# A change to a kernel

A Trainium2 kernel in raw Bass. Each change is traced through the code before it is run; then its result is given, and at the end why.

## The inputs

From the reference program:

~~~python
D_MODEL = 1024
BATCH = 1
SEQ = 512
DEPTH = 4
CTX_LEN = 256
GRID_W = 64
N_MIXERS = 3
WIDTH = D_MODEL
POOL_WINDOWS = (2, 4, 8, 16)
N_POOL_GROUPS = 4
POOL_GROUP = WIDTH // N_POOL_GROUPS
HEAD_DIM = 64
N_HEADS = WIDTH // HEAD_DIM
WIN_ROWS_MAX = 8
WIN_COLS = 16
CONV_WIDTH = 3
EPS = 1e-6
N_POOL_LAYERS = (DEPTH + 2) // 3
N_NA_LAYERS = (DEPTH + 1) // 3
N_CONV_LAYERS = DEPTH // 3
DEPTH_2 = 2
AXIS_DIM = HEAD_DIM // 2
ATTN_WIDTH = D_MODEL // 2
N_Q_HEADS = ATTN_WIDTH // HEAD_DIM
N_KV_HEADS = N_Q_HEADS // 4
KV_WIDTH = N_KV_HEADS * HEAD_DIM
FOURIER_WIDTH = D_MODEL // 4
FOURIER_GROUP = 64
N_FOURIER_GROUPS = FOURIER_WIDTH // FOURIER_GROUP
GMLP_WIDTH = D_MODEL // 4
GMLP_HEAD = 64
N_GMLP_HEADS = GMLP_WIDTH // GMLP_HEAD
CHUNK = 128
Q_BLOCK = 128
MIX_WIDTH = ATTN_WIDTH + FOURIER_WIDTH + GMLP_WIDTH
IN_WIDTH = ATTN_WIDTH + 2 * KV_WIDTH + FOURIER_WIDTH + 2 * GMLP_WIDTH
D_FF = 4 * D_MODEL
ROPE_THETA = 10000.0
_drawn_inputs = setup_inputs
def setup_inputs(seed=0):
    out = dict(first_inputs(seed))
    for name, value in second_inputs(seed + 1).items():
        if name != "x":
            out[name + "_2"] = value
    return out
def setup_inputs(seed=0):
    import zlib
    import numpy as np
    out = dict(_drawn_inputs(seed))
    spreads = {}
    factors = {'ctx': 2.821,
     'norm_g': 4.098,
     'ada_b': 3.607,
     'na_rpb': 8.0,
     'conv_db': 8.0,
     'final_g': 2.781,
     'ctx_2': 5.621,
     'norm1_g_2': 8.0,
     'norm2_g_2': 4.55,
     'q_norm_g_2': 8.0,
     'k_norm_g_2': 8.0,
     'gmlp_v_g_2': 8.0,
     'b_spatial_2': 8.0}
    for name, (base, spread) in spreads.items():
        noise = np.random.default_rng([zlib.crc32(name.encode()), seed]).standard_normal(out[name].shape)
        drawn = base * np.exp(spread * noise) if base else spread * noise
        out[name] = __import__('jax').numpy.asarray(drawn.astype(out[name].dtype))
    for name, factor in factors.items():
        out[name] = (out[name] * factor).astype(out[name].dtype)
    return out
~~~

## The kernel

This version passes the check below. Parts that the changes do not touch are left out, as marked.

~~~python
from contextlib import ExitStack
import numpy as np
from concourse import mybir
P = 128
D = 1024
KT = D // P
TX, TC = 512, 256
TT = TX + TC
NT = TT // P
EPS = 1e-6
F32 = mybir.dt.float32
F32R = mybir.dt.float32r
ALU = mybir.AluOpType
ACT = mybir.ActivationFunctionType
AX = mybir.AxisListType
GRID_W, ROWS, WIN = 64, 8, 16
NDR = 2 * 8 - 1
NDC = 2 * WIN - 1
NHEADS_NA = 16
PADL = 8
UX, UC = 0, TX + 2 * PADL
UW = TX + TC + 4 * PADL
WINDOWS = (2, 4, 8, 16)
MASKED = -1e30
NA_CHUNKS = ((4, 5, 0, 1), (4, 5, 0, 1, 2), (4, 5, 2, 3, 1), (4, 5, 2, 3))
NA_PLACE = ((0, 1, 4, 5), (0, 1, 2, 4, 5), (4, 5, 1, 2, 3), (4, 5, 2, 3))
NA_BIAS_W = 5 * P
N_SECT = 24
DMA_SCRATCH = 2048
GELU_C = 0.7978845608028654
GELU_A = 0.044715
SECT0 = [0, 3, 6, 9, 12, 18]
CTX_SECT = {0, 1, 2, 3, 4} | set(range(12, 18)) | {18, 19}
class Step:
    def __init__(self, kind, T=None, m=None, src=None, ev=None, part=None, pair=None, grp=None, layer=None, sect=None,
                 nxT=0, k=None, g=None, c=None, x0=None, what=None, half=None, qt=None, st=None, eb=None, nk=None,
                 first=False, na=False, col=None, tile=None, q0=None, n0=None, nn=None, in_end=None, has_turn=False, late=False,
                 after=()):
        self.kind, self.T, self.m, self.src, self.ev, self.part, self.pair = kind, T, m, src, ev, part, pair
        self.grp, self.layer, self.sect, self.nxT, self.k, self.g, self.c = grp, layer, sect, nxT, k, g, c
        self.x0, self.what, self.half, self.qt, self.st, self.eb, self.nk = x0, what, half, qt, st, eb, nk
        self.first, self.na, self.col, self.tile, self.q0, self.n0, self.nn = first, na, col, tile, q0, n0, nn
        self.in_end, self.has_turn, self.after, self.late = in_end, has_turn, list(after), late
        self.turn, self.w, self.ada = None, None, []
        self.pt, self.reader, self.scores, self.trans, self.of, self.in_turn = 0, self, None, None, None, False
        self.partner, self.joined, self.back, self.fill = None, False, None, 0
        self.idle = 0
        self.swap, self.swapped = False, False
        self.buf, self.behind_pool = 0, None
        self.tok, self.twin, self.split, self.prepares, self.rounds = None, None, None, None, None
        self.temps = None
        self.begun, self.tiles, self.units, self.inputs = False, (), (), ()
        self.own, self.inline, self.inside = False, False, {}
        self.both, self.twice = False, False
        self.behind = None
        self.rest_at, self.rests = None, []
        self.aside = False
def parts_of(s):
    if s.tok is not None:
        return [(int(s.tok[0] >= TX), *s.tok)]
    return [(0, 0, TX)] if s.T == TX else [(0, 0, TX), (1, TX, TC)]
HALVES = {TX: ((0, TC), (TC, TC)), TT: ((0, TX), (TX, TC))}
def scale_at(lo):
    return TX if lo == TC else lo
ACT_ONLY, DVE_ONLY = {"u", "v", "cg", "sk", "sq", "sf"}, {"cv", "cb"}
def ends_in(s):
    if s.kind in ("upart", "early", "scores", "trans", "pvmm", "back", "cond_rows"):
        return None
    if s.kind in ("gtrans", "four1") or (s.kind == "adape" and s.sect == 0) or (s.kind == "unit" and s.ev in ACT_ONLY):
        return "act"
    return "dve"
def plan():
    steps = []
    ada_queue = [(s, k) for s in range(N_SECT) for k in range(KT)]
    results = []
    def add(kind, **a):
        s = Step(kind, **a)
        s.i = len(steps)
        steps.append(s)
        return s
# ... lines 81 to 95 left out
    def half_unit(src, ev, T, part, m=0, **a):
        return add("unit" if part else "upart", src=src, ev=ev, T=T, m=m, part=part, has_turn=True, **a)
    def full(src, ev, T, m=0, after=(), chunks=1, **a):
        s = add("unit", src=src, ev=ev, T=T, m=m, part=None, has_turn=True, **a)
        s.after = list(after)
        if ev == "xupd" and m == KT - 1:
            owed[0] += 1
            chunks = 0
        with_ada(s, chunks)
        if ev == "xupd" and a["nxT"]:
            add("xsum", T=T, m=m)
        return s
# ... lines 108 to 111 left out
    def first_norm(T, sect):
        st = add("nstat", T=T, g=0, sect=sect)
        back = add("back", T=T)
        st.after, back.after = [steps[st.i - 1]], [st]
        st.inline = back.inline = True
# ... lines 117 to 121 left out
        back.reader, tiles[0].back = tiles[-1], back
        add("cond_rows", k=0)
        return tiles
    def updated_norm(src, T, after, sect_u, g, sect, late=False):
        for m in range(KT - 3):
            full(src, "xupd", T, m, after=after if m == 0 else (), sect=sect_u, nxT=T, late=late and m == 0)
        at = {}
        def part(m, tok):
            at[m, tok] = s = add("unit", src=src, ev="xupd", T=T, m=m, sect=sect_u, nxT=T, has_turn=True)
            s.tok, s.twin = tok, at.get((m, a))
            if tok is a:
                s.twin = None
                if m < KT - 1:
                    with_ada(s)
                else:
                    owed[0] += 1
            at[m, tok, "sum"] = x = add("xsum", T=T, m=m)
            x.tok = tok
        def stat(tok):
            s = add("nstat", T=T, g=g, sect=sect)
            s.tok, s.after = tok, [at[KT - 1, tok, "sum"]]
            return s
        def spread(tok, st):
            s = add("back", T=T)
            s.tok, s.after = tok, [st]
            return s
        def tiles_of(tok, back, ks):
            for k in ks:
                tiles[tok].append(add("ntile", T=T, k=k, g=g, sect=sect))
                tiles[tok][-1].tok, tiles[tok][-1].back = tok, back
            back.reader = tiles[tok][-1]
# ... lines 153 to 160 left out
        st = stat(a)
        st.rounds = st.prepares = at[KT - 3, b]
        back = spread(a, st)
# ... lines 164 to 175 left out
        back.inline = st_b.inline = back_b.inline = True
        return (a, tiles[a]), (b, tiles[b]), {3: [st_b], 6: [back_b]}
    def norm(T, g, sect):
        assert not ada_queue or ada_queue[0][0] > sect + 1
        add("gain", g=g, T=T, sect=sect)
        add("nstat", T=T, g=g, sect=sect)
        back = add("back", T=T, g=g)
        tiles = [add("ntile", T=T, k=k, g=g, sect=sect) for k in range(KT)]
        back.reader, tiles[0].back = tiles[-1], back
        return tiles
    def join(u, v, split=None):
        u.partner, v.joined = v, True
        if split is not None:
            u.split, u.inside = split[0:2], split[2]
# ... lines 190 to 205 left out
        end = us[-1].i
        gate_end = [s for s in steps[end:] if s.kind == "unit"][-1]
        for half in range(2):
# ... lines 209 to 219 left out
    def first_of_pair(j, e):
        made[e] = full("H", e, TT if e in "kv" else TX, 0, pair=0)
# ... lines 222 to 225 left out
    sc, tr, pv, soft = {}, {}, {}, {}
    def na_scores(n, q, k):
        sc[n] = add("scores", na=True, pair=n // 8, half=n % 8 // 4, qt=n % 4, st=0, eb=n % 2, n0=n, nk=len(NA_CHUNKS[n % 4]))
        sc[n].after = [q, k]
    def na_trans(n):
        tr[n] = add("trans", na=True, eb=n % 2, col=n % 2 * P, nk=len(NA_CHUNKS[n % 4]), qt=n % 4)
        tr[n].after = [soft[n - 1]]
    def na_soft(n):
        soft[n] = add("soft", na=True)
        soft[n].scores, soft[n].trans = sc.get(n + 1), tr.get(n)
        for x in (soft[n].scores, soft[n].trans):
            if x is not None:
                x.reader = soft[n]
    def na_pv(n):
        mm = add("pvmm", nk=NT, has_turn=True, na=True, qt=n % 4)
        mm.after = [soft[n + 1], vt]
        return mm
    def na_pv_out(n, mm):
        pv[n] = mm.reader = add("pv", na=True, pair=n // 8, tile=n // 8, half=n % 8 // 4, q0=n % 4 * P)
        pv[n].of = mm
# ... lines 246 to 250 left out
    vt.after = [made["v"]]
# ... lines 252 to 303 left out
    for L in range(2):
        both = L == 0
        T = TT if both else TX
# ... lines 307 to 330 left out
        sk = full("H", "sk", TT, 0, after=tiles, layer=L, what="sk", chunks=0)
        sk.own = True
# ... lines 333 to 336 left out
        sk.first_tile = first_tile
# ... lines 338 to 360 left out
        def four1():
            if four:
                m, n0 = four.pop(0)
                ab.append(add("four1", m=m, n0=n0, nn=min(4, nts - n0), has_turn=True, in_end=last_in))
        four1()
        hn = add("hnorm", T=last_in.T, what="sgv", m=1, layer=L, st=0)
        hn.after = [last_in]
        gt, gsp = {}, {}
        def gtrans(m):
            gt[m] = add("gtrans", T=T, m=m, has_turn=True)
            gt[m].after = [hn_of["sgv", m]]
        def spgate(m):
            for n0 in range(0, nts, 4):
                add("spgate", T=T, m=m, n0=n0, nn=min(4, nts - n0), layer=L, has_turn=True).after = [gt[m]]
        gtrans(0)
        back = add("back", T=T)
        four1()
        back.reader = hn_of["sgv", 1] = add("gnorm", T=T, m=1, layer=L)
        back.reader.back = back
# ... lines 380 to 387 left out
        for m in range(4):
            for half in range(2):
                for qt in range(4):
                    todo.append((m, half, qt, NT))
        n_full = len(todo)
        for m in range(4 if both else 0):
            for half in range(2):
                todo.append((m, half, 4, 2))
        def group(n):
            return n // 2 if n < n_full else n - n_full // 2
        sc, tr, pv_of, soft = {}, {}, {}, {}
        def s_soft(n):
            soft[n] = add("soft", na=False)
            soft[n].scores, soft[n].trans = sc.get(n + 2), tr.get(n)
            for x in (soft[n].scores, soft[n].trans):
                if x is not None:
                    x.reader = soft[n]
        def s_scores(n):
            if n < len(todo):
                m, half, qt, nk = todo[n]
                sc[n] = add("scores", na=False, pair=m, half=half, qt=qt, st=n % 2, eb=n % 2, nk=nk)
                sc[n].after, sc[n].both = [qk], qt == 4
        def s_pv(n):
            mm = add("pvmm", nk=todo[n][3])
            mm.pt = group(n) % 2
            mm.after = [soft[n + (n < n_full)], vt]
            return mm
        def s_pv_out(n, of):
            m, half, qt, nk = todo[n]
            pv_of[m] = of.reader = add("pv", na=False, pair=m, tile=m, half=half, q0=qt * P)
            pv_of[m].of = of
        mix = []
# ... lines 420 to 486 left out
    fills = [0, 0]
# ... lines 488 to 497 left out
        s.a1, s.d1 = a, d
    return steps, w, results
def build_blocks(nc, A, out):
    steps, n_units, results = plan()
    with ExitStack() as ctx:
        at = [DMA_SCRATCH + 128]
        def sb(name, shape, dt=F32, offset=None):
            size = int(np.prod(shape[1:])) * 4
            if offset is None:
                offset = at[0]
                at[0] += (size + 31) // 32 * 32
            return nc.alloc_sbuf_tensor_at(name, list(shape), dt, offset=offset)
        Xx = sb("x_lat", [P, KT, TX])
        xc_at = at[0]
        Xc = sb("x_ctx", [P, KT, TC])
        BIAS = [sb(f"bias{n}", [P, NA_BIAS_W], F32, xc_at + n * NA_BIAS_W * 4) for n in range(3)]
        h_at = at[0]
        Hh, Hl = sb("h_hi", [P, KT, TT], F32R), sb("h_lo", [P, KT, TT], F32R)
        RAW = sb("w_raw", [P, 2, D])
        Wh, Wl = sb("w_hi", [P, 3, D], F32R), sb("w_lo", [P, 3, D], F32R)
        ADR = sb("ada_raw", [P, 2, D])
        ACC = sb("ada_acc", [P, D])
        CROW = sb("cond_rows", [P, 2, D])
        T = []
        t_at = []
        for n in range(4):
            t_at.append(at[0])
            T.append(sb(f"tmp{n + 1}", [P, UW]))
        T1, T2, T3, T4 = T
        IDN, ONES, BONES, PERM = (sb(n, [P, P]) for n in ("ident", "ones", "head_ones", "rope_swap"))
        CS = sb("dft64", [P, 2 * P])
        MOD = sb("modulation", [P, N_SECT, 2, KT])
        ADAB = sb("ada_bias", [P, N_SECT, KT])
        NG = sb("norm_gains", [P, 9, KT])
        CV, CVT, SC = sb("cond", [P, 4, KT]), sb("cond_tanh", [P, 4, KT]), sb("cond_silu", [P, 4, KT])
        PSC = sb("pool_scale", [P, 2, KT])
        CW = sb("conv_cols", [P, 4, KT])
        HG = sb("head_gains", [P, 2, 4])
        EDGE = sb("pool_edges", [P, 4, 2, PADL])
        GA = sb("gain_cols", [P, 2, KT])
        ST = sb("softmax_stats", [P, 2, 8])
        EPSC, SQT = sb("eps", [P, 1]), sb("sqrt_tmp", [P, 1])
        RMS = sb("rms", [P, 2 * NT])
        ar = at[0]
        def arena(name, shape, dt, off):
            return sb(name, shape, dt, ar + off)
        K1 = 1024
        Dh, Dl = arena("d_hi", [P, KT, TT], F32R, 0), arena("d_lo", [P, KT, TT], F32R, 24 * K1)
        G, U = arena("gate", [P, KT, TT], F32, 48 * K1), arena("u_padded", [P, UW], F32, 72 * K1)
        Oh, Ol = arena("o_hi", [P, KT, TX], F32R, 0), arena("o_lo", [P, KT, TX], F32R, 16 * K1)
        PTh, PTl = [arena("pt_hi0", [P, NT, 256], F32R, 32 * K1)], [arena("pt_lo0", [P, NT, 256], F32R, 38 * K1)]
        Qh, Ql = arena("q_hi", [P, 2, TX], F32R, 44 * K1), arena("q_lo", [P, 2, TX], F32R, 48 * K1)
        Kh, Kl = arena("k_hi", [P, 2, TT], F32R, 52 * K1), arena("k_lo", [P, 2, TT], F32R, 58 * K1)
        Vh, Vl = arena("v_hi", [P, NT, P], F32R, 64 * K1), arena("v_lo", [P, NT, P], F32R, 67 * K1)
        G2 = arena("na_gate", [P, 2, TX], F32, 70 * K1)
        Z = arena("conv_in", [P, TX + 2], F32, 70 * K1)
        SQh, SQl = arena("sq_hi", [P, 4, TT], F32R, 0), arena("sq_lo", [P, 4, TT], F32R, 12 * K1)
        SKh, SKl = arena("sk_hi", [P, TT], F32R, 24 * K1), arena("sk_lo", [P, TT], F32R, 27 * K1)
        F = arena("fourier_in", [P, 2, TT], F32, 44 * K1)
        SU = arena("gmlp_u", [P, 2, TT], F32, 50 * K1)
        GV = arena("gmlp_v", [P, 2, TT], F32, 56 * K1)
        PTh.append(arena("pt_hi1", [P, NT, 256], F32R, 44 * K1))
        PTl.append(arena("pt_lo1", [P, NT, 256], F32R, 50 * K1))
        OWN = [GV[:, n, :] for n in range(2)]
        GT = [x[:, 0:TT].rearrange("p (n f) -> p n f", f=P) for x in (T1, T3)]
        AB = arena("fourier_mid", [P, NT, 2, 256], F32, 32 * K1)
        ROPC, ROPS = arena("rope_cos", [P, TX], F32, 70 * K1), arena("rope_sin", [P, TX], F32, 72 * K1)
        WS, BS = arena("w_spatial", [P, 512], F32, 74 * K1), arena("b_spatial", [P, 2, P], F32, 30 * K1)
        DC = sb("dft_cos", [P, 4, TX], F32, h_at)
        DS = sb("dft_sin", [P, 4, TX], F32, h_at + KT * TT * 4)
        Mh, Ml = arena("m_hi", [P, KT, TT], F32R, 0), arena("m_lo", [P, KT, TT], F32R, 24 * K1)
        EX, PADDED = [T4, T2], [U, T3]
        PVT = arena("pv_tmp", [P, 256], F32, 74 * K1)
        adx_a, adx_b = arena("ada_first_a", [P, 12, D], F32, 0), sb("ada_first_b", [P, 4, D], F32, h_at)
        AROW = arena("ada_rows", [P, 2, D], F32, 48 * K1)
        ADX = [adx_a[:, n] if n < 12 else adx_b[:, n - 12] for n in range(2 * KT)]
        PS = ctx.enter_context(nc.psum_tensor("turns", [P, 2, 1024], F32))
        SP_ = ctx.enter_context(nc.psum_tensor("scores", [P, 2, 1024], F32))
        def sem(name):
            return ctx.enter_context(nc.semaphore(name))
        raw_landed = [sem(f"raw_landed{n}") for n in range(2)]
        w_rounded, w_split = sem("w_rounded"), sem("w_split")
        ada_landed = [sem(f"ada_landed{n}") for n in range(2)]
        ada_done = sem("ada_done")
        crow_in, crow_tanh, crow_made = sem("cond_rows_in"), sem("cond_rows_tanh"), sem("cond_rows_made")
        cond_in = sem("cond_in")
        adx_in = [sem(f"ada_first_in{n}") for n in range(2 * KT)]
        turn_mm = sem("turn_mm")
        score_mm = [sem(f"score_mm{n}") for n in range(2)]
        act_done, dve_done = sem("act_done"), sem("dve_done")
# ... lines 588 to 612 left out
        sk_steps = [s for s in by_kind["unit"] if s.ev == "sk"]
        def segs(t):
            return [(0, TX)] if t == TX else [(0, TX), (TX, TC)]
        def halves_of(s):
            return [(0, 0, TX)] + ([(TC + 4, TX, TC)] if s.T == TT else [])
        def row_at(sect, half):
            n = 2 * sect + half
            return n // 3, 32 * (n % 3)
        def by_cols(ap):
            return ap.rearrange("p (b r c) -> p r b c", b=4, r=ROWS, c=WIN)
        def by_rows(ap):
            return ap.rearrange("p (r b c) -> p r b c", b=4, r=ROWS, c=WIN)
        def blocks(ap, q0):
            return ap.rearrange("p (r b c) -> p b r c", b=4, r=ROWS, c=WIN)[:, q0 // P:q0 // P + 2]
        def paired(ap):
            return ap.rearrange("p (b r c) -> p b r c", b=2, r=ROWS, c=WIN)
        def score_at(qt):
            local = (len(NA_CHUNKS[qt]) - 2) * P
            return (TX - local, TX - local, TX) if qt < 2 else (TX - TC, TX, TX - TC)
        def bank_of(s):
            return SP_[:, 1, :] if s.aside else PS[:, s.turn % 2, :]
        def xseg(lo, m, sz):
            return Xx[:, m, lo:lo + sz] if lo < TX else Xc[:, m, lo - TX:lo - TX + sz]
        block = ctx.enter_context(nc.Block())
        @block.sync
        def _(sp):
            sp.dma_start(CV[:], A["cond"]).then_inc(cond_in, 16)
            sp.dma_start(Xx[:], A["xT"].rearrange("(k p) t -> p k t", p=P)).then_inc(x_in, 16)
            sp.dma_start(Xc[:], A["ctxT"].rearrange("(k p) t -> p k t", p=P)).then_inc(x_in, 16)
            for dst, src in ((ONES, "ones"), (IDN, "ident"), (BONES, "bones"), (PERM, "perm"), (CS, "dft64"), (ADAB, "adab"),
                             (NG, "normg"), (PSC, "psc"), (CW, "cw"), (HG, "hg"), (EDGE, "edge")):
                sp.dma_start(dst[:], A[src]).then_inc(consts_in, 16)
            for n in range(2 * KT):
                if n >= 2 * KT - 2:
                    w = n - 2 * KT + 2
                    sp.dma_start(RAW[:, w, :], A["wpack"][w]).then_inc(raw_landed[w], 16)
                sp.dma_start(ADX[n], A["adapack"][n % 2 * KT + n // 2]).then_inc(adx_in[n], 16)
            for c in range(2):
                sp.dma_start(CROW[:, c, :], A["crow"][c:c + 1, :].broadcast_to((P, D))).then_inc(crow_in, 16)
            for w in range(2, 4):
                sp.wait_ge(w_split, w - 1)
                sp.dma_start(RAW[:, w % 2, :], A["wpack"][w]).then_inc(raw_landed[w % 2], 16)
            chunk = 2 * KT
            for s in steps:
                for _ in s.ada:
                    if chunk >= 2 * KT + 2:
                        sp.wait_ge(ada_done, chunk - 1 - 2 * KT)
                    sp.dma_start(ADR[:, chunk % 2, :], A["adapack"][chunk]).then_inc(ada_landed[chunk % 2], 16)
                    chunk += 1
                if s.kind == "unit" and turn_of_w[s.w] == s.turn and s.w + 4 < n_units:
                    w = s.w + 4
                    sp.wait_ge(w_split, w - 1)
                    sp.dma_start(RAW[:, w % 2, :], A["wpack"][w]).then_inc(raw_landed[w % 2], 16)
                if s.swap:
                    sp.wait_ge(ada_done, chunk - 2 * KT)
                    for c in range(2):
                        sp.dma_start(CROW[:, c, :], A["crow"][2 + c:3 + c, :].broadcast_to((P, D))).then_inc(crow_in, 16)
                if s is na_norm_end:
                    sp.wait_ge(dve_done, s.d1)
                    for n in range(2):
                        sp.dma_start(BIAS[n][:], A["bias"][n]).then_inc(bias_in[n], 16)
                if s.kind == "scores" and s.na and s.n0 + 2 < len(na_scores):
                    n = s.n0 + 2
                    if n >= 3:
                        sp.wait_ge(dve_done, na_scores[n - 3].reader.d1)
                    sp.dma_start(BIAS[n % 3][:], A["bias"][n]).then_inc(bias_in[n % 3], 16)
                if s is first_ctx2:
                    sp.wait_ge(dve_done, na_pv_end.d1)
                    sp.dma_start(Xc[:], A["ctxT_2"].rearrange("(k p) t -> p k t", p=P)).then_inc(ctx2_in, 16)
                if s in sk_steps:
                    L = sk_steps.index(s)
                    sp.wait_ge(dve_done, s.first_tile.d1)
                    sp.dma_start(ROPC[:], A["rope_cos"]).then_inc(sp_in, 16)
                    sp.dma_start(ROPS[:], A["rope_sin"]).then_inc(sp_in, 16)
                    sp.dma_start(WS[:], A["wsp"][L]).then_inc(sp_in, 16)
                    sp.dma_start(BS[:], A["bsp"][L]).then_inc(sp_in, 16)
                if s in four_first:
                    sp.wait_ge(turn_mm, s.in_end.turn + 1)
                    sp.dma_start(DC[:], A["dft_cos"]).then_inc(dft_in, 16)
                    sp.dma_start(DS[:], A["dft_sin"]).then_inc(dft_in, 16)
            for m, s in enumerate(results):
                sp.wait_ge(dve_done, s.d1)
                sp.dma_start(out[m * P:m * P + P, :], Xx[:, m, :]).then_inc(out_done, 16)
            sp.wait_ge(out_done, 16 * KT)
        @block.gpsimd
        def _(pool):
            for s in steps:
                if s in n_scaled:
                    x = s.scores
                    pool.wait_ge(dve_done, s.d1)
                    for j in range(1 + x.both):
                        ex = EX[x.eb][:, j * x.nk * P:(j + 1) * x.nk * P]
                        ins = pool.tensor_scalar(ex, ex, ST[:, x.eb, 6 + j:7 + j], None, ALU.mult)
                    ins.then_inc(ex_scaled, 1)
        @block.tensor
        def _(pe):
            def wait_steps(after):
                a = max([x.a1 for x in after if ends_in(x) == "act"], default=0)
                d = max([x.d1 for x in after if ends_in(x) == "dve"], default=0)
                if a:
                    pe.wait_ge(act_done, a)
                if d:
                    pe.wait_ge(dve_done, d)
            def free_turn(s):
                if s.aside:
                    free_scores(1, s)
                elif s.turn >= 2:
                    x = step_of_turn[s.turn - 2].reader
                    if x in nth_pooled:
                        pe.wait_ge(pool_scaled, nth_pooled[x])
                    else:
                        wait_steps([x])
            last_scores = [None, None]
            def free_scores(b, s):
                if last_scores[b] is not None:
                    wait_steps([last_scores[b].reader])
                last_scores[b] = s
            def keep_warm(n, turn=None):
                if turn is not None:
                    wait_steps([step_of_turn[turn - 2].reader])
                    dst = PS[:, turn % 2, 0:256]
                else:
                    if last_scores[1] is not None:
                        wait_steps([last_scores[1].reader])
                    dst = SP_[:, 1, 0:256]
                for _ in range(n):
                    pe.matmul(dst, ONES[:], CS[:], start=True, stop=True)
            src_of = {"H": (Hh, Hl), "O": (Oh, Ol), "M": (Mh, Ml), "D": (Dh, Dl)}
            def three_pass(dst, wh, wl, xh, xl, parts, first, last):
                for n, (w, x) in enumerate(((wh, xh), (wh, xl), (wl, xh))):
                    for _, lo, sz in parts:
                        ins = pe.matmul(dst[:, lo:lo + sz], w, x[:, lo:lo + sz], start=first and n == 0,
                                        stop=last and n == 2)
                return ins
            def tile(s, k, first, last, parts=None, final=1):
                if len(s.after) == KT:
                    wait_steps(s.after[k:k + 1])
                xh, xl = src_of[s.src]
                col = (s.grp * 2 + k if s.ev == "poolmix" else k) * P
                x = s.m // 2 * 2 + k if s.ev == "poolmix" else k
                ins = three_pass(bank_of(s), Wh[:, s.w % 3, col:col + P], Wl[:, s.w % 3, col:col + P],
                                 xh[:, x, :], xl[:, x, :], parts or parts_of(s), first and s.part != 1, last and s.part != 0)
                if last and final and s.part != 0:
                    ins.then_inc(turn_mm, final)
# ... lines 757 to 795 left out
            def stat_sums(s):
                for n in range(s.T // P) if s.tok is None else range(s.tok[0] // P, sum(s.tok) // P):
                    ins = pe.matmul(SP_[:, 1, n:n + 1], T4[:, n * P:n * P + P], ONES[:, 0:1], start=True, stop=True)
                for n in range(TX // P if s.g == 4 else 0):
                    ins = pe.matmul(SP_[:, 1, 2 * NT + n:2 * NT + n + 1], T3[:, n * P:n * P + P], ONES[:, 0:1], start=True, stop=True)
                ins.then_inc(score_mm[1], 1)
            def scale_back(s):
                for n in range(s.T // P) if s.tok is None else range(s.tok[0] // P, sum(s.tok) // P):
                    c = n * P if s.tok is None else scale_at(s.tok[0]) + n * P - s.tok[0]
                    ins = pe.transpose(SP_[:, 0, c:c + P], (T4 if s.g == 4 else T3)[:, n * P:n * P + P], IDN[:])
                ins.then_inc(score_mm[0], 1)
            def run_inside(u, j):
                for x in u.inside.get(j, ()):
                    head_step(x)
            def norm_step(x):
                wait_steps(x.after)
                if x.kind == "nstat":
                    free_scores(1, x)
                    stat_sums(x)
                else:
                    if x.tok[0] == 0:
                        free_scores(0, x)
                    last_scores[0] = x
                    scale_back(x)
# ... lines 820 to 866 left out
            for s in steps:
# ... lines 868 to 872 left out
                elif s.kind == "adape":
                    if s.joined:
                        continue
                    pe.wait_ge(consts_in, 16 * 11)
                    pe.wait_ge(dve_done, 1)
                    pe.wait_ge(rows_cleared, 1)
                    for k in range(KT):
# ... lines 880 to 897 left out
                elif s.kind == "nstat":
                    if s.tok is None and s.g != 0:
                        keep_warm(8)
                    if s.tok is None:
                        pe.wait_ge(dve_done, s.d0)
                    else:
                        wait_steps(s.after)
                    free_scores(1, s)
                    stat_sums(s)
                elif s.kind == "back":
                    if s.tok is None:
                        pe.wait_ge(dve_done, s.d0)
                    else:
                        wait_steps(s.after)
                    free_scores(0, s)
                    scale_back(s)
                elif s.kind == "hnorm":
                    if s.what == "sgv" and s.m:
                        keep_warm(6)
                    wait_steps(s.after)
# ... lines 918 to 923 left out
                elif s.kind == "scores":
                    wait_steps(s.after)
                    if s.na and s.n0:
                        pe.wait_ge(na_scores_read, s.n0)
                        last_scores[0] = s
                    else:
                        free_scores(s.st, s)
                    r = slice(64 * s.half, 64 * s.half + 64)
                    q = slice(s.qt * P, s.qt * P + P)
                    if s.both:
                        for j in range(2):
                            q = slice(TX + j * P, TX + j * P + P)
                            for n, (x, y) in enumerate(((SQh, SKh), (SQh, SKl), (SQl, SKh))):
                                ins = pe.matmul(SP_[:, s.st, j * TC:j * TC + TC], x[r, s.pair, q], y[r, TX:TT], start=n == 0, stop=n == 2)
                        ins.then_inc(score_mm[s.st], 1)
                        continue
                    if s.na:
                        qh, ql, kh, kl = (x[r, s.pair % 2] for x in (Qh, Ql, Kh, Kl))
                    else:
                        qh, ql, kh, kl = SQh[r, s.pair], SQl[r, s.pair], SKh[r], SKl[r]
                    for n, (x, y) in enumerate(((qh, kh), (qh, kl), (ql, kh))):
                        if s.na:
                            _, at_l, at_c = score_at(s.qt)
                            k0, nl = min(c for c in NA_CHUNKS[s.qt]) * P, (s.nk - 2) * P
                            pe.matmul(SP_[:, 0, at_l:at_l + nl], x[:, q], y[:, k0:k0 + nl], start=n == 0, stop=n == 2)
                            ins = pe.matmul(SP_[:, 0, at_c:at_c + TC], x[:, q], y[:, TX:TT], start=n == 0, stop=n == 2)
                        else:
                            for lo, sz in segs(TT):
                                ins = pe.matmul(SP_[:, s.st, lo:lo + sz], x[:, q], y[:, lo:lo + sz], start=n == 0, stop=n == 2)
                    ins.then_inc(score_mm[s.st], 1)
                elif s.kind == "trans":
                    if s.na:
                        wait_steps(s.after)
                        free_scores(1, s)
                        dst = SP_[:, 1, :]
                    else:
                        pe.wait_ge(ex_scaled, n_scaled[s.after[0]])
# ... lines 961 to 1004 left out
                elif s.kind == "spgate":
                    wait_steps(s.after)
                    free_turn(s)
                    pe.wait_ge(sp_in, 64 * (s.layer + 1))
                    for n in range(s.nn):
                        ins = pe.matmul(PS[:, b, n * 256:n * 256 + 256], GT[s.m][:, s.n0 + n, :], WS[:, s.m * 256:s.m * 256 + 256],
                                        start=True, stop=True)
                    ins.then_inc(turn_mm, 1)
                elif s.kind == "four1":
                    pe.wait_ge(act_done, s.a0)
                    free_turn(s)
                    for n in range(s.nn):
# ... lines 1017 to 1033 left out
        def _(act):
            given, taken, own = [0], [0], [0]
            def give(ins):
                given[0] += 1
                ins.then_inc(for_dve, 1)
            def take():
                taken[0] += 1
                act.wait_ge(for_act, taken[0])
            def chain(ins):
                own[0] += 1
                ins.then_inc(act_own, 1)
                act.wait_ge(act_own, own[0])
            def done(ins):
                ins.then_inc(act_done, 1)
            def load_table(f):
                chain(act.activation(SQT[:], EPSC[:], f))
            def scores_in(b, s):
                act.wait_ge(score_mm[b], s.fill)
            def round_unit(w):
                if w < n_units:
                    act.wait_ge(raw_landed[w % 2], 16 * (w // 2 + 1))
                    if w >= 3:
                        act.wait_ge(turn_mm, turn_of_w[w - 3] + 1)
                    act.activation(Wh[:, w % 3, :], RAW[:, w % 2, :], ACT.Copy).then_inc(w_rounded, 1)
            prev = None
            for s in steps + [None]:
# ... lines 1060 to 1086 left out
                if s.temps is not None:
                    act.wait_ge(dve_done, s.temps.d1)
                elif s.behind_pool is not None:
                    act.wait_ge(dve_done, s.behind_pool.d1)
                elif s.d0 and not by_piece:
                    act.wait_ge(dve_done, s.d0)
                if s.a0 and not by_piece:
                    act.wait_ge(act_done, s.a0)
                b = None if s.turn is None else s.turn % 2
                ps = None if b is None else bank_of(s)
# ... lines 1097 to 1133 left out
                elif s.kind == "hnorm":
                    scores_in(0, s)
                    n = 2 * t // P
                    give(act.activation(RMS[:, 0:n], SP_[:, 0, 0:n], ACT.Sqrt, bias=EPSC[:], scale=1.0 / 64))
                    if s.what == "sgv":
                        load_table(ACT.Exp if s.m else ACT.Tanh)
                elif s.kind == "rope":
                    scores_in(0, s.back)
                    scores_in(1, s)
                    take()
                    if s.what == "sk":
                        dst = SKh[:, 0:t]
                    else:
                        dst = SQh[:, s.m, 0:t]
                    give(act.activation(dst, (OWN[1] if s.own else T2)[:, 0:t], ACT.Copy))
                elif s.kind == "vtrans":
                    scores_in(1, s)
                    give(act.activation(Vh[:], SP_[:, 1, 0:TT].rearrange("p (n f) -> p n f", f=P), ACT.Copy))
                elif s.kind == "soft":
                    x = s.trans
                    if x is not None:
                        if s.na:
                            scores_in(1, x)
                            src = SP_[:, 1, 0:x.nk * P]
# ... lines 1158 to 1161 left out
                        give(act.activation(PTh[x.pt][:, 0:x.nk, x.col:x.col + wide], src.rearrange("p (n q) -> p n q", q=wide),
                                            ACT.Copy))
                    x = s.scores
                    if x is not None:
                        st, ex, nk = ST[:, x.eb, :], EX[x.eb], x.nk * P
                        scores_in(x.st, x)
                        if s.na:
# ... lines 1169 to 1252 left out
        def _(dve):
            taken, own = [0], [0]
            chunk = [0]
            def give(ins):
                ins.then_inc(for_act, 1)
            def take():
                taken[0] += 1
                dve.wait_ge(for_dve, taken[0])
            def chain(ins):
                own[0] += 1
                ins.then_inc(dve_own, 1)
                dve.wait_ge(dve_own, own[0])
            def done(ins):
                ins.then_inc(dve_done, 1)
            def scores_in(b, s):
                dve.wait_ge(score_mm[b], s.fill)
            def tt(dst, x, y, op):
                return dve.tensor_tensor(dst, x, y, op)
            def stt(dst, x, c, y, op0, op1):
                return dve.scalar_tensor_tensor(out=dst, in0=x, scalar=c, in1=y, op0=op0, op1=op1)
            def ada_chunk(sect, k):
                n = chunk[0]
                dve.wait_ge(ada_landed[n % 2], 16 * (n // 2 + 1))
                if n:
                    dve.wait_ge(ada_done, n)
                both = sect in CTX_SECT
                for c in range(1 + both):
                    dump = ACC[:] if c < both else ADR[:, n % 2, :]
                    ins = dve.tensor_tensor_reduce(dump, ADR[:, n % 2, :], CROW[:, c, :], 0.5, ADAB[:, sect, k:k + 1],
                                                   ALU.mult, ALU.add, MOD[:, sect, c, k:k + 1])
                ins.then_inc(ada_done, 1)
                chunk[0] += 1
            def cond_rows(n):
                for c in range(2):
                    dve.wait_ge(crow_tanh, 2 * n - 1 + c)
                    stt(CROW[:, c, :], ACC[:], 1.0, CROW[:, c, :], ALU.add, ALU.mult).then_inc(crow_made, 1)
                dve.wait_ge(crow_made, 2 * n)
            def normed(s, k):
                dst = (T1, T2)[k % 2]
                for c, lo, sz in parts_of(s):
                    at = scale_at(lo)
                    ins = stt(dst[:, lo:lo + sz], xseg(lo, k, sz), GA[:, c, k:k + 1], SP_[:, 0, at:at + sz], ALU.mult, ALU.mult)
                ins.then_inc(tile_scaled, 1)
            def sum_squares(k, parts, sq=T1):
                for lo, sz in parts:
                    if k == 0:
                        ins = dve.tensor_copy(T4[:, lo:lo + sz], sq[:, lo:lo + sz])
                    else:
                        ins = tt(T4[:, lo:lo + sz], T4[:, lo:lo + sz], sq[:, lo:lo + sz], ALU.add)
                return ins
            def window_means(s):
# ... lines 1304 to 1322 left out
                done(tt(Dl[:, s.m, 0:s.T], f[:, 0:s.T], Dh[:, s.m, 0:s.T].bitcast(F32), ALU.subtract))
            def rest(lo_dst, src, hi, scale=None):
                if scale is None:
                    return tt(lo_dst, src, hi.bitcast(F32), ALU.subtract)
                return stt(lo_dst, src, scale, hi.bitcast(F32), ALU.mult, ALU.subtract)
            def split_unit(w):
                if w < n_units:
                    dve.wait_ge(w_rounded, w + 1)
                    if w >= 3:
                        dve.wait_ge(turn_mm, turn_of_w[w - 3] + 1)
                    tt(Wl[:, w % 3, :], RAW[:, w % 2, :], Wh[:, w % 3, :].bitcast(F32), ALU.subtract).then_inc(w_split, 1)
# ... lines 1334 to 1336 left out
            for s in steps:
# ... lines 1338 to 1340 left out
                if ends_in(s) == "dve":
                    if s.a0:
                        dve.wait_ge(act_done, s.a0)
                    if s.d0:
                        dve.wait_ge(dve_done, s.d0 - (s.ev == "poolmix" and s.m > 0))
                    if s.turn is not None:
                        dve.wait_ge(turn_mm, s.turn + 1)
# ... lines 1348 to 1436 left out
                elif s.kind == "gnorm":
                    scores_in(0, s.back)
                    done(stt(GV[:, s.m, 0:t], GV[:, s.m, 0:t], HG[:, s.layer, 2 + s.m:3 + s.m], SP_[:, 0, 0:t],
                             ALU.mult, ALU.mult))
                elif s.kind == "rope":
                    scores_in(0, s.back)
                    scores_in(1, s)
                    if s.what == "sk":
                        dve.wait_ge(sp_in, 64 * (s.layer + 1))
                    x, y = OWN if s.own else (T1, T2)
                    tt(T4[:, 0:TX], x[:, 0:TX], ROPC[:], ALU.mult)
                    chain(tt(y[:, 0:TX], SP_[:, 1, 0:TX], ROPS[:], ALU.mult))
                    chain(tt(T4[:, 0:TX], T4[:, 0:TX], y[:, 0:TX], ALU.add))
                    c = 1.0 if s.what == "sk" else 0.125
                    ins = stt(y[:, 0:TX], T4[:, 0:TX], c, SP_[:, 0, 0:TX], ALU.mult, ALU.mult)
                    if t == TT:
                        ins = stt(y[:, TX:TT], x[:, TX:TT], c, SP_[:, 0, TX:TT], ALU.mult, ALU.mult)
                    give(ins)
                    take()
                    hi, lo = (SKh[:, 0:t], SKl[:, 0:t]) if s.what == "sk" else (SQh[:, s.m, 0:t], SQl[:, s.m, 0:t])
                    done(rest(lo, y[:, 0:t], hi))
                elif s.kind == "vtrans":
                    scores_in(1, s)
                    take()
                    done(rest(Vl[:], SP_[:, 1, 0:TT].rearrange("p (n f) -> p n f", f=P), Vh[:]))
                elif s.kind == "soft":
                    x = s.scores
                    if x is not None:
                        st, ex, nk = ST[:, x.eb, :], EX[x.eb], x.nk * P
                        scores_in(x.st, x)
                        if s.na:
                            dve.wait_ge(bias_in[x.n0 % 3], 16 * (x.n0 // 3 + 1))
                            s0 = score_at(x.qt)[0]
                            bias = BIAS[x.n0 % 3][:, 0:nk]
                            dve.tensor_tensor_reduce(ex[:, 0:nk], SP_[:, 0, s0:s0 + nk], bias, -1.0, 3.0e38, ALU.add, ALU.min,
# ... lines 1472 to 1533 left out
                elif s.kind == "unit":
# ... lines 1535 to 1547 left out
                    elif s.ev == "poolmix":
                        z = (T1, T2)[m % 2]
                        stt(z[:, 0:t], ps[:, 0:t], PSC[:, s.layer, m:m + 1], G[:, m, 0:t], ALU.mult, ALU.mult).then_inc(pool_scaled, 1)
                        for k in ([m - 1] if m else []) + ([m] if m == KT - 1 else []):
                            take()
# ... lines 1553 to 1600 left out
                if s.ada and s.d1:
                    dve.wait_ge(dve_done, s.d1)
                for sect, k in s.ada:
                    ada_chunk(sect, k)
                if s.swapped:
                    cond_rows(2)
def four_scale(n):
    return float(1.0 / np.sqrt(n * 64.0))
def unit_columns(w, cols):
    return np.ascontiguousarray(w[:, cols].reshape(-1, P, len(cols)).transpose(1, 0, 2)).reshape(P, -1)
# ... lines 1611 to 1642 left out
    at = np.full((4, ROWS, WIN, NA_BIAS_W), NDR * NDC + 1)
# ... lines 1644 to 1666 left out
    def cols(w, m0, n=P):
        units.append(unit_columns(w, np.arange(m0, m0 + n)))
    def pool_units(j):
        for m in range(16):
            cols(i["pool_w_in"][j], m * P)
        grp = i["pool_w_grp"][j]
        for half in range(2):
            units.append(np.concatenate([unit_columns(grp[m // 2], np.arange(m % 2 * P, m % 2 * P + P))
                                         for m in range(half * 4, half * 4 + 4)], 1))
        for m in range(8):
            cols(i["pool_w_out"][j], m * P)
# ... lines 1678 to 1691 left out
    for L in range(2):
# ... lines 1693 to 1731 left out
def kernel(**inputs):
    import concourse.bacc as bacc
    from concourse.bass_utils import run_bass_kernel_spmd
    arrays = layout(inputs)
    nc = bacc.Bacc("TRN2", target_bir_lowering=False, num_devices=1, dynamic_dma_scratch_size=DMA_SCRATCH)
    aps = {k: nc.dram_tensor("in_" + k, v.shape, mybir.dt.from_np(v.dtype), kind="ExternalInput").ap()
           for k, v in arrays.items()}
    out = nc.dram_tensor("out_xT", (D, TX), F32, kind="ExternalOutput").ap()
    build_blocks(nc, aps, out)
    r = run_bass_kernel_spmd(nc, [{"in_" + k: v for k, v in arrays.items()}], core_ids=[0])
    return r.results[0]["out_xT"].T[None]
~~~

## The check

Each version is built for the chip and then run in the instruction-level simulator with its race detector on. The run must end, and the outputs must be finite and agree with the reference within bounds. A version can fail by a data race, a semaphore race, a deadlock, NaN or inf, wrong values, a read of memory that it has not written, or a refusal by the build. The simulator fills memory that was never written with NaN and refuses most reads of bytes that still belong to an earlier tile.

## Change 1, to the kernel above

~~~diff
--- before.py
+++ after.py
@@ -63,6 +63,7 @@
 def scale_at(lo):
     return TX if lo == TC else lo
 ACT_ONLY, DVE_ONLY = {"u", "v", "cg", "sk", "sq", "sf"}, {"cv", "cb"}
+HEAD_ROWS = (slice(0, 64), slice(64, 128))
 def ends_in(s):
     if s.kind in ("upart", "early", "scores", "trans", "pvmm", "back", "cond_rows"):
         return None
@@ -405,7 +406,7 @@
         def s_scores(n):
             if n < len(todo):
                 m, half, qt, nk = todo[n]
-                sc[n] = add("scores", na=False, pair=m, half=half, qt=qt, st=n % 2, eb=n % 2, nk=nk)
+                sc[n] = add("scores", na=False, layer=L, pair=m, half=half, qt=qt, st=n % 2, eb=n % 2, nk=nk)
                 sc[n].after, sc[n].both = [qk], qt == 4
         def s_pv(n):
             mm = add("pvmm", nk=todo[n][3])
@@ -516,6 +517,7 @@
         RAW = sb("w_raw", [P, 2, D])
         Wh, Wl = sb("w_hi", [P, 3, D], F32R), sb("w_lo", [P, 3, D], F32R)
         ADR = sb("ada_raw", [P, 2, D])
+        acc_at = at[0]
         ACC = sb("ada_acc", [P, D])
         CROW = sb("cond_rows", [P, 2, D])
         T = []
@@ -552,7 +554,8 @@
         G2 = arena("na_gate", [P, 2, TX], F32, 70 * K1)
         Z = arena("conv_in", [P, TX + 2], F32, 70 * K1)
         SQh, SQl = arena("sq_hi", [P, 4, TT], F32R, 0), arena("sq_lo", [P, 4, TT], F32R, 12 * K1)
-        SKh, SKl = arena("sk_hi", [P, TT], F32R, 24 * K1), arena("sk_lo", [P, TT], F32R, 27 * K1)
+        SKh = [arena(f"sk_hi{n}", [P, TT], F32R, (24 + 3 * n) * K1) for n in range(2)]
+        SKl = [arena(f"sk_lo{n}", [P, TT], F32R, (70 + 4 * n) * K1) for n in range(2)]
         F = arena("fourier_in", [P, 2, TT], F32, 44 * K1)
         SU = arena("gmlp_u", [P, 2, TT], F32, 50 * K1)
         GV = arena("gmlp_v", [P, 2, TT], F32, 56 * K1)
@@ -561,8 +564,8 @@
         OWN = [GV[:, n, :] for n in range(2)]
         GT = [x[:, 0:TT].rearrange("p (n f) -> p n f", f=P) for x in (T1, T3)]
         AB = arena("fourier_mid", [P, NT, 2, 256], F32, 32 * K1)
-        ROPC, ROPS = arena("rope_cos", [P, TX], F32, 70 * K1), arena("rope_sin", [P, TX], F32, 72 * K1)
-        WS, BS = arena("w_spatial", [P, 512], F32, 74 * K1), arena("b_spatial", [P, 2, P], F32, 30 * K1)
+        ROPC, ROPS = (sb(x, [P, TX], F32, acc_at + n * TX * 4) for n, x in enumerate(("rope_cos", "rope_sin")))
+        WS, BS = arena("w_spatial", [P, 512], F32, 62 * K1), arena("b_spatial", [P, 2, P], F32, 30 * K1)
         DC = sb("dft_cos", [P, 4, TX], F32, h_at)
         DS = sb("dft_sin", [P, 4, TX], F32, h_at + KT * TT * 4)
         Mh, Ml = arena("m_hi", [P, KT, TT], F32R, 0), arena("m_lo", [P, KT, TT], F32R, 24 * K1)
@@ -633,6 +636,9 @@
             return SP_[:, 1, :] if s.aside else PS[:, s.turn % 2, :]
         def xseg(lo, m, sz):
             return Xx[:, m, lo:lo + sz] if lo < TX else Xc[:, m, lo - TX:lo - TX + sz]
+        def ended(s):
+            return (act_done, s.a1) if ends_in(s) == "act" else (dve_done, s.d1)
+        keys_cleared = sem("key_rows_cleared")
         block = ctx.enter_context(nc.Block())
         @block.sync
         def _(sp):
@@ -682,6 +688,7 @@
                 if s in sk_steps:
                     L = sk_steps.index(s)
                     sp.wait_ge(dve_done, s.first_tile.d1)
+                    sp.wait_ge(*ended(s))
                     sp.dma_start(ROPC[:], A["rope_cos"]).then_inc(sp_in, 16)
                     sp.dma_start(ROPS[:], A["rope_sin"]).then_inc(sp_in, 16)
                     sp.dma_start(WS[:], A["wsp"][L]).then_inc(sp_in, 16)
@@ -697,6 +704,12 @@
         @block.gpsimd
         def _(pool):
             for s in steps:
+                if s in sk_steps:
+                    pool.wait_ge(*ended(s))
+                    for h, r in enumerate(HEAD_ROWS):
+                        for x in (SKh, SKl):
+                            ins = pool.memset(x[1 - h][r, :], 0.0)
+                    ins.then_inc(keys_cleared, 1)
                 if s in n_scaled:
                     x = s.scores
                     pool.wait_ge(dve_done, s.d1)
@@ -930,17 +943,18 @@
                         free_scores(s.st, s)
                     r = slice(64 * s.half, 64 * s.half + 64)
                     q = slice(s.qt * P, s.qt * P + P)
+                    if not s.na:
+                        pe.wait_ge(keys_cleared, s.layer + 1)
+                        qh, ql, kh, kl = SQh[:, s.pair], SQl[:, s.pair], SKh[s.half], SKl[s.half]
                     if s.both:
                         for j in range(2):
                             q = slice(TX + j * P, TX + j * P + P)
-                            for n, (x, y) in enumerate(((SQh, SKh), (SQh, SKl), (SQl, SKh))):
-                                ins = pe.matmul(SP_[:, s.st, j * TC:j * TC + TC], x[r, s.pair, q], y[r, TX:TT], start=n == 0, stop=n == 2)
+                            for n, (x, y) in enumerate(((qh, kh), (qh, kl), (ql, kh))):
+                                ins = pe.matmul(SP_[:, s.st, j * TC:j * TC + TC], x[:, q], y[:, TX:TT], start=n == 0, stop=n == 2)
                         ins.then_inc(score_mm[s.st], 1)
                         continue
                     if s.na:
                         qh, ql, kh, kl = (x[r, s.pair % 2] for x in (Qh, Ql, Kh, Kl))
-                    else:
-                        qh, ql, kh, kl = SQh[r, s.pair], SQl[r, s.pair], SKh[r], SKl[r]
                     for n, (x, y) in enumerate(((qh, kh), (qh, kl), (ql, kh))):
                         if s.na:
                             _, at_l, at_c = score_at(s.qt)
@@ -1141,11 +1155,12 @@
                     scores_in(0, s.back)
                     scores_in(1, s)
                     take()
+                    y = OWN[1] if s.own else T2
                     if s.what == "sk":
-                        dst = SKh[:, 0:t]
+                        for h, r in enumerate(HEAD_ROWS):
+                            give(act.activation(SKh[h][r, 0:t], y[r, 0:t], ACT.Copy))
                     else:
-                        dst = SQh[:, s.m, 0:t]
-                    give(act.activation(dst, (OWN[1] if s.own else T2)[:, 0:t], ACT.Copy))
+                        give(act.activation(SQh[:, s.m, 0:t], y[:, 0:t], ACT.Copy))
                 elif s.kind == "vtrans":
                     scores_in(1, s)
                     give(act.activation(Vh[:], SP_[:, 1, 0:TT].rearrange("p (n f) -> p n f", f=P), ACT.Copy))
@@ -1452,9 +1467,14 @@
                     if t == TT:
                         ins = stt(y[:, TX:TT], x[:, TX:TT], c, SP_[:, 0, TX:TT], ALU.mult, ALU.mult)
                     give(ins)
-                    take()
-                    hi, lo = (SKh[:, 0:t], SKl[:, 0:t]) if s.what == "sk" else (SQh[:, s.m, 0:t], SQl[:, s.m, 0:t])
-                    done(rest(lo, y[:, 0:t], hi))
+                    if s.what == "sk":
+                        for h, r in enumerate(HEAD_ROWS):
+                            take()
+                            ins = rest(SKl[h][r, 0:t], y[r, 0:t], SKh[h][r, 0:t])
+                    else:
+                        take()
+                        ins = rest(SQl[:, s.m, 0:t], y[:, 0:t], SQh[:, s.m, 0:t])
+                    done(ins)
                 elif s.kind == "vtrans":
                     scores_in(1, s)
                     take()
~~~

### Trace

1. Hunks in order.
 - `HEAD_ROWS`: partition slices 0:64 and 64:128.
 - `s_scores`: passes `layer=L`.
 - `acc_at`: records the byte offset of `ACC`.
 - `SKh`, `SKl`: become two tiles each. `SKh` at arena 24K and 27K, `SKl` at 70K and 74K.
 - `ROPC`, `ROPS`: move onto `ACC`. `WS` moves from 74K to 62K.
 - `ended`, and a new semaphore `keys_cleared`.
 - sync: an extra wait before the four `sp_in` loads.
 - gpsimd: four memsets per `sk` step.
 - tensor: self-attention scores contract over 128 rows.
 - scalar and vector `rope`: keys written in two halves.

2. Arena map in the self-attention layer: SQh 0–12K, SQl 12–24K, SKh[0] 24–27K, SKh[1] 27–30K, BS 30–31K, AB or PT0 32–44K, F or PTh[1] 44–50K, SU or PTl[1] 50–56K, GV 56–62K, WS 62–64K, Vh 64–67K, Vl 67–70K, SKl[0] 70–73K, SKl[1] 74–77K. `[P, 512]` F32 is 2 KiB, so WS ends exactly where Vh starts. The old second key tile `SKl` at 27K becomes `SKh[1]`. No two of these live tiles overlap.

3. Does the arena still fit? Running total in bytes: 2176 at the start; Xx 18560; Xc 26752; Hh/Hl 75904; RAW 84096; Wh/Wl 108672; ADR 116864; ACC 120960; CROW 129152; T1–T4 (3200 each) 141952; four square constants 144000; CS 145024; MOD 146560; ADAB 147328; NG 147616; CV/CVT/SC 148000; PSC 148064; CW 148192; HG 148224; EDGE 148480; GA 148544; ST 148608; EPSC/SQT 148672; RMS 148736. The highest arena byte is 148736 + 77*1024 = 227584. The Trainium skill gives 224 KiB = 229376 active bytes per partition; the descriptor scratch here is the 2048 bytes already at the bottom. 1792 bytes remain.

4. Are all key bytes written? `pool.memset(x[1 - h][r, :], 0.0)` with h=0 clears rows 0:64 of tile 1; with h=1, rows 64:128 of tile 0. ACT writes `SKh[h][r, 0:t]`: rows 0:64 of tile 0 and 64:128 of tile 1. DVE writes the same rows of `SKl[h]`. For `sk`, t is TT = 768, the full width. Every row of every tile has one writer, and memset rows never meet computed rows.

5. Does the head selection agree? `SKh[s.half]` keeps rows `64*half` onward and zeroes the others. The query slice `SQh[:, s.pair]` carries both heads, so the unwanted head meets zeros and adds 0. Half 0 and half 1 both give the former sum. With `s.both`, queries are columns 512–639 and 640–767 and keys `y[:, TX:TT]`: the same shapes, 128 contraction rows. PSUM targets and start/stop flags are unchanged.

6. Are the memsets ordered with their readers? Pool waits `ended(s)`, that is `(act_done, s.a1)`, because `sk` is in `ACT_ONLY`; PE waits `keys_cleared >= layer + 1`, 1 then 2. Only the fourth memset increments. The Trainium skill's GPSIMD page says a Q7 core takes instruction N+1 after its own share of N, and an instruction completes when all eight cores are done, so the fourth's completion covers the first three. For L=1, the old keys' PE reads precede the L=0 output, its update, the next norm and then `sk`. The clear is therefore after them.

7. Earlier owners of 70–77K: G, U, G2, Z and PVT, all written or read by layers whose outputs feed `tiles`, on which `sk` waits. PVT at 74K meets SKl[1]. If self-attention `pv` used PVT, the low part of head 1's keys would be destroyed during the score loop. The `pv` code is left out; the 256-wide buffer fits the NA block pairs, whose gate makes a temporary natural, but that is not shown.

8. Handshake in `rope`. DVE gives `for_act` once and ACT takes once. For `sk`, ACT gives `for_dve` twice and DVE takes twice, `SKl[0]` after the first and `SKl[1]` after the second. For `sq` one give meets one take. The second subtract alone carries `done`, so `dve_done` still rises once per step and the planned d1 numbers stand. `rest` does the `bitcast(F32)` itself, so dropping none of it is needed at the call. Inputs and output of each subtract start at the same partition, 0 or 64.

9. Can the extra SP wait hang? At step `sk`, SP first issues that unit's `w + 4` load, and only then waits for the end of `sk`. Weights for `sk` and the next three units were requested by earlier steps, and ada loads up to here were issued too. `sk` needs neither ROPC nor WS; its rope step comes afterwards. No cycle appears. `sp_in` still gains 64 per layer.

10. ROPC and ROPS are 2048 bytes each, and ACC is 4096, so the two tables exactly cover ACC. ACC is written by `dump = ACC[:] if c < both else ADR[...]`: only for sections in `CTX_SECT`, since c=0, both=0 gives ADR. It also holds the tanh rows for `cond_rows`. Earlier chunks: DVE issues them before the tiles, `sk` needs every tile, and the added `sp.wait_ge(*ended(s))` puts the load behind that. `first_tile` alone might not cover a chunk between the first and last tiles; the new wait does.

11. Can a context chunk run after the load and before the last query rope? Sections 20–23 are harmless (not in `CTX_SECT`), so L=1 is safe: its norm asserts that sections through 19 are gone. For L=0 the assertion gives only sections 12 and 13 done. 16 chunks are taken at the start, of the 160 through section 19; the units of the pool, NA and conv layers before this one take more. `sk` has `chunks=0`. `with_ada` and the query units are left out, so the exact count cannot be closed. A chunk there would put products into the cosine table.

12. Operand rules: Pool writes SBUF only, on 64 partitions starting at 0 or 64; F32R destinations are 4-byte. The Trainium skill does not say whether a memset may produce a float32r matmul operand, which leaves a small build risk.

13. Weighing: space, partitions, handshakes, waits and shapes all close. The riskiest new access is the rope read of `ROPC` on ACC's bytes; before `sk`, `sp.wait_ge(*ended(s))` orders it, and after `sk` it depends on unseen chunk pacing. The added wait fits a layout chosen with those chunks in mind. PVT and the pacing are the remaining doubts. The forecast is a narrow pass.

Verdict before the run: it passes the check (chance of passing: 57 in 100).

### Result

The version was refused by the build.

~~~text
AssertionError: memset: ap has dtype dt.float32r, which MEMSET cannot write (the compiler back end fails NEFF generation with NCC_IXCG864, an ISA check); memset a float32 bitcast of the access pattern instead, ap.bitcast(dt.float32), which fills it with the constant's float32 bits (a float32r matmul truncates the low 12 mantissa bits of whatever the tile holds)
  line 1760, in kernel: build_blocks(nc, aps, out)
  line 704, in build_blocks: @block.gpsimd
  line 711, in _: ins = pool.memset(x[1 - h][r, :], 0.0)
~~~

## Trying a fix

Step 12 left this open as a build risk. `SKh` and `SKl` are `F32R`, so `pool.memset(x[1 - h][r, :], 0.0)` hands MEMSET dtype float32r, which the assertion at the call refuses. The destination needs an F32 view; the line is the only printed memset, and serves all four clears.

~~~diff
--- before.py
+++ after.py
@@ -709,5 +709,5 @@
                     for h, r in enumerate(HEAD_ROWS):
                         for x in (SKh, SKl):
-                            ins = pool.memset(x[1 - h][r, :], 0.0)
+                            ins = pool.memset(x[1 - h][r, :].bitcast(F32), 0.0)
                     ins.then_inc(keys_cleared, 1)
                 if s in n_scaled:
~~~

The F32 view names the same rows and bytes, and zero has the same bit pattern in both types, so the refusal goes and the matmuls still read zeros. The patch adds no space or wait. What the refusal may have hidden remains: a context chunk writing `ACC` under the cosine table, or `PVT` at 74K meeting `SKl[1]`. Both rest on left-out lines, so passing is only somewhat likelier than failing. Chance of passing: 64 in 100.

The patched version passed the check.

The run confirms that the F32 view clears the build's refusal and that the version then meets the simulator's checks; it was not run on a chip. The patch cures the fault: the fill is now a write that the instruction can make, on the same bytes and in the same order. It gives up nothing of the change, and no other printed line fills an F32R tile. The pass shows no failure from `PVT` or the context chunks, though the lines that settle both are left out.

## Why change 1 failed

The rule comes from the build's message: a fill may not name its output as float32r, whatever the element size, and can go through a float32 view instead. The view leaves the constant's float32 bits, and for 0.0 the matmul's truncation has nothing to lose. Before the change no printed fill touched the key tiles: an ACT copy wrote all of `SKh` and a DVE subtract all of `SKl`, and the scores read only the rows of one head.

The trace in hindsight. Step 12 reached the right line and went on from it. It wrote that F32R destinations are "4-byte", called the dtype question a "small build risk", and step 13 left it out of the weighing. Element size does not settle which dtypes an instruction may write, and a memset need not accept every dtype that ACT and DVE arithmetic may write. The other printed writers of F32R tiles are ACT copies and DVE arithmetic, while DVE reads of them go through `bitcast(F32)`. A fill was thus a new kind of write to such a tile, and that deserved more weight than the space total.

Step 3 holds. The PVT and chunk-pacing doubts of steps 7 and 11 were not the failure, and the patched version, which keeps those lines, passed.

To carry over. When a change adds a memset on a float32r tile, check the dtype of the access pattern as well as its size and memory: MEMSET cannot write float32r, and a float32 bitcast of the access pattern serves instead.
